# A change to a kernel

A Trainium2 kernel in Tile. Each change is traced through the code before it is run; then its result is given, and at the end why.

## The inputs

From the reference program:

~~~python
D_MODEL = 1024
BATCH = 1
SEQ = 256
DEPTH = 2
CHUNK = 64
N_MEM = 256
D_MIX = D_MODEL
D_GLA = D_MIX // 2
D_SGU = D_MIX - D_GLA
GLA_HEADS = 4
D_QK = D_GLA // 2
GLA_DK = D_QK // GLA_HEADS
GLA_DV = D_GLA // GLA_HEADS
GATE_RANK = 16
GATE_TEMP = 16.0
SGU_GROUPS = 4
SGU_BLOCK = 128
SGU_CH = D_SGU // SGU_GROUPS
XATTN_HEADS = 4
XATTN_DH = D_MODEL // XATTN_HEADS
N_EXPERTS = 16
N_EXPERT_GROUPS = 4
EXPERTS_PER_GROUP = N_EXPERTS // N_EXPERT_GROUPS
TOP_K = 2
D_EXPERT = D_MODEL // 2
DN_ALPHA = (2.0 * DEPTH) ** 0.25
DN_BETA = (8.0 * DEPTH) ** -0.25
LN_EPS = 1e-5
RMS_EPS = 1e-6
D_IN = 2 * D_QK + 2 * D_GLA + GATE_RANK + 2 * D_SGU
DEPTH_2 = 1
F32 = jnp.float32
EPS = 1e-6
PLE_DIM = 256
A_HEADS = 8
A_HEAD_DIM = 64
A_WIDTH = A_HEADS * A_HEAD_DIM
MOBA_BLOCK = 256
MOBA_TOPK = 3
MOBA_QCHUNK = 16
SSD_D_INNER = D_MODEL
SSD_HEAD_DIM = 64
SSD_HEADS = SSD_D_INNER // SSD_HEAD_DIM
SSD_GROUPS = 2
SSD_D_STATE = 128
SSD_CONV = 4
SSD_CHUNK = 256
MOE_GROUPS = 4
OFF_Q = 0
def setup_inputs(seed=0):
    out = dict(first_inputs(seed))
    for name, value in second_inputs(seed + 1).items():
        if name != "x":
            out[name + "_2"] = value
    return out
def setup_inputs(seed=0):
    import zlib
    import numpy as np
    out = dict(_drawn_inputs(seed))
    spreads = {}
    factors = {'d_skip_2': 5.133,
     'ssd_norm_g_2': 3.056,
     'ffn_norm_g_2': 2.682,
     'b_rg_2': 4.382,
     'b_re_2': 8.0,
     'final_norm_g_2': 2.857}
    for name, (base, spread) in spreads.items():
        noise = np.random.default_rng([zlib.crc32(name.encode()), seed]).standard_normal(out[name].shape)
        drawn = base * np.exp(spread * noise) if base else spread * noise
        out[name] = jnp.asarray(drawn.astype(out[name].dtype))
    for name, factor in factors.items():
        out[name] = (out[name] * factor).astype(out[name].dtype)
    return out
~~~

## The kernel

This version passes the check below. Parts that the changes do not touch are left out, as marked.

~~~python
from contextlib import nullcontext
import concourse.bass as bass
import concourse.tile as tile
from concourse import mybir
F32 = mybir.dt.float32
F32R = mybir.dt.float32r
I32 = mybir.dt.int32
BF16 = mybir.dt.bfloat16
AF = mybir.ActivationFunctionType
OP = mybir.AluOpType
AX = mybir.AxisListType
PSUM = bass.MemoryType.PSUM
T = 256
D = 1024
KT = D // 128
NE = 16
CAP = 64
ALPHA = 4.0 ** 0.25
NEG = -1.0e30
class Net:
    def __init__(self, tc, aps, cap=CAP, fallback=True, layers=2, bufs=(7, 6, 9, 2), flex=(4, 5, 4), late=2,
                 hp=("ln", "xm"), ao=1, plat=6, an=((2, 4), (3, 5), 3)):
        self.hp = hp
        self.ao = ao
        self.plat = plat
        self.an = an
        self.late = late
        self.flex = flex
        self.early = {}
        self.ready = {}
        self.due = []
        self.bufs = bufs
        self.layers = layers
        self.tc, self.nc, self.a = tc, tc.nc, aps
        self.cap = cap
        self.fallback = fallback
    def t8(self, name, shape=None, dtype=F32):
        return self.sb.tile(shape or [128, 2, 1024], dtype, tag="t8", name=name, bufs=self.NT8)
    def s2(self, name, shape, dtype=F32):
        return self.sb.tile(shape, dtype, tag="s2", name=name, bufs=6)
    def sm(self, name, shape, dtype=F32, bufs=2):
        return self.sb.tile(shape, dtype, tag=name, name=name, bufs=bufs)
    def const(self, name, shape, dtype=F32):
        return self.sb.tile(shape, dtype, tag="c_" + name, name=name, bufs=1)
    def acc(self, shape, name="acc"):
        return self.ps.tile(shape, F32, tag="y", name=name, bufs=4)
    def rp(self, shape, name="rp"):
        return self.ps.tile(shape, F32, tag="r", name=name, bufs=4)
    def mm(self, out, l, r, start, stop):
        return self.nc.tensor.matmul(out, lhsT=l, rhs=r, start=start, stop=stop, skip_group_check=True)
    def pin(self, ins):
        self.tc.keep_in_program_order(ins)
        return ins
    def mmp(self, *a):
        return self.pin(self.mm(*a))
    def flip(self, out, a):
        return self.pin(self.nc.tensor.transpose(out, a, self.ident))
    def tt(self, out, a, b, op):
        return self.nc.vector.tensor_tensor(out, a, b, op=op)
    def mul(self, out, a, b):
        return self.tt(out, a, b, OP.mult)
    def add(self, out, a, b):
        self.tt(out, a, b, OP.add)
    def stt(self, out, a, s, b, op0, op1, **k):
        return self.nc.vector.scalar_tensor_tensor(out, a, s, b, op0=op0, op1=op1, **k)
    def ts(self, out, a, s1, s2, op0, op1=None):
        if op1 is None:
            return self.nc.vector.tensor_scalar(out, a, s1, None, op0=op0)
        return self.nc.vector.tensor_scalar(out, a, s1, s2, op0=op0, op1=op1)
    def act(self, out, a, f, **k):
        return self.nc.scalar.activation(out, a, f, **k)
    def cp(self, out, a):
        return self.nc.scalar.activation(out, a, AF.Copy)
    def rsqrt(self, out, v, eps, scale=1.0, near=False):
        n = v.shape[-1]
        (self.nc.vector if near else self.nc.gpsimd).tensor_scalar(out, v, scale, eps, op0=OP.mult, op1=OP.add)
        self.nc.gpsimd.tensor_tensor(out, out, self.mhalf[:, :n], op=OP.pow)
    def bcast(self, ap1, n):
        return bass.AP(tensor=ap1.tensor, offset=ap1.offset, ap=[[0, 128], [1, n]])
    def setup(self):
        nc = self.nc
        self.ident = self.const("ident", [128, 128])
        self.mhalf = self.const("mhalf", [128, 16])
        d = self.jp = self.s2("jp", [128, 128])
        nc.gpsimd.iota(d, pattern=[[1, 128]], base=0, channel_multiplier=-1,
                       allow_small_or_imprecise_dtypes=True)
        self.ts(self.ident, d, 0.0, None, OP.is_equal)
        nc.vector.memset(self.mhalf, -0.5)
    def setup1(self):
# ... lines 90 to 93 left out
        self.half = self.const("half", [128, 2])
        self.iot = self.const("iot", [128, CAP])
        self.slot = self.const("slot", [128, 1])
        self.tri4 = self.const("tri4", [128, 4, 4])
        nc.vector.memset(self.ones, 1.0)
        self.upb = self.const("upb", [128, 128], BF16)
        self.ts(self.upb, d, 0.0, None, OP.is_gt)
        self.oneb = self.const("oneb", [128, 128], BF16)
        nc.vector.memset(self.oneb, 1.0)
        self.ts(self.upinc, d, 0.0, None, OP.is_ge)
        self.ts(self.later, d, 0.0, 1.0 / 16.0, OP.is_lt, OP.mult)
        nc.vector.memset(self.later[64:128, 0:64], 0.0)
        nc.vector.memset(self.half, 0.0)
        nc.vector.memset(self.half[0:64, 0:1], 1.0 / 16.0)
        nc.vector.memset(self.half[64:128, 1:2], 1.0 / 16.0)
        self.side = self.const("side", [128, 2])
        self.ts(self.side, self.half, 16.0, None, OP.mult)
        self.i2 = self.const("i2", [128, 64])
        self.add(self.i2, self.ident[:, 0:64], self.ident[:, 64:128])
        nc.gpsimd.iota(self.iot, pattern=[[1, CAP]], base=1, channel_multiplier=0,
                       allow_small_or_imprecise_dtypes=True)
        if self.cap < CAP:
            nc.vector.memset(self.iot[:, self.cap:], -1.0)
        scr = self.s2("scr", [128, 128])
        self.stt(scr[:, 0:64], self.i2, 1.0, self.iot, OP.mult, OP.mult, accum_out=self.slot)
        e = self.s2("e4", [128, 4, 4])
        nc.gpsimd.iota(e, pattern=[[-1, 4], [1, 4]], base=0, channel_multiplier=0,
                       allow_small_or_imprecise_dtypes=True)
        self.ts(self.tri4, e, 0.0, -1.0e-37, OP.is_lt, OP.mult)
    def load(self, W, k0, segs, nk=4):
        n = sum(s[1] for s in segs)
        raw = self.sb.tile([128, nk, n], F32, tag="raw", name="raw", bufs=self.NRAW)
        o = 0
        for c0, w in segs:
            self.tc.keep_in_program_order(self.nc.sync.dma_start(
                raw[:, :, o:o + w], W[k0 * 128:(k0 + nk) * 128, c0:c0 + w].rearrange("(k p) f -> p k f", p=128)))
            o += w
        return raw
    def piece(self, W, k0, segs, nk=4):
        key = W.tensor.name, W.offset, k0, segs[0][0]
        if key in self.ready:
            return self.ready.pop(key)
        raw = self.early.pop(key, None)
        if raw is None:
            raw = self.load(W, k0, segs, nk)
        n = raw.shape[-1]
        gr = self.GR if n <= 512 else 1
        out = []
        for j in range(0, nk, gr):
            hl = self.sb.tile([128, 2, gr, n], F32R, tag="hl", name="whl", bufs=self.NHL)
            self.split(hl[:, 0], hl[:, 1], raw[:, j:j + gr])
            out += [(hl[:, 0, i], hl[:, 1, i]) for i in range(gr)]
        return out
    def ahead(self, split, items):
        for i, (W, k0, segs, nk) in enumerate(items):
            key = W.tensor.name, W.offset, k0, segs[0][0]
            if i < split:
                self.ready[key] = self.piece(W, k0, segs, nk)
            else:
                self.early[key] = self.load(W, k0, segs, nk)
    def preload(self, i, Wg, Wu, Wd):
        n = self.flex[i]
        self.rooms = ["t8"] * n + ["raw"] * self.NRAW + ["hl"] * self.NHL + ["vec"]
        self.loaded = 0
        todo = [(w, e, h) for p in range(2) for w in (0, 1) for h in range(2) for e in (2 * p, 2 * p + 1)]
        self.experts = {}
        for key in todo[:self.NRAW + n]:
            self.experts[key] = self.expert_load((Wg, Wu, Wd), *key)
    def expert_load(self, W, w, e, h):
        if self.loaded < len(self.rooms):
            room = self.rooms[self.loaded]
        else:
            m = (self.loaded - len(self.rooms)) % (self.NRAW + self.NHL)
            room = "raw" if m < self.NRAW else "hl"
        self.loaded += 1
        k, f = (8, 512) if w < 2 else (4, 1024)
        n = {"raw": self.NRAW, "hl": self.NHL, "t8": self.NT8, "vec": 1}[room]
        raw = self.sb.tile([128, k // 2, f], F32, tag=room, name="we", bufs=n)
        self.tc.keep_in_program_order(self.nc.sync.dma_start(
            raw, W[w][e].rearrange("(p k) f -> p k f", k=k)[:, h * (k // 2):(h + 1) * (k // 2), :]))
        return raw
    def expert(self, W, w, e, h):
        key = w, e, h
        return self.experts.pop(key) if key in self.experts else self.expert_load(W, w, e, h)
    def split(self, hi, lo, src):
        self.cp(hi, src)
        return self.tt(lo, src, hi.bitcast(F32), OP.subtract)
    def urgent(self, what):
        return self.tc.high_priority() if what in self.hp else nullcontext()
    def after(self, ins):
        return self.tc.issue_after(ins) if ins else nullcontext()
    def proj(self, x, W, segs, tok=(), feat=(), kt=KT):
        xh, xl = x
        A = {(tt, i): self.acc([128, n]) for i, (c, n) in enumerate(tok) for tt in range(2)}
        Fp = [self.acc([128, 2, T], "facc") for _ in range((len(feat) + 1) // 2)]
        nk = min(kt, 4 if sum(s[1] for s in segs) <= 512 else 2)
        for kh in range(kt // nk):
# ... lines 191 to 211 left out
    def transpose_split(self, src, kt=KT, name="xT"):
        r = self.t8(name + "h", [128, kt, T], F32R), self.t8(name + "l", [128, kt, T], F32R)
        with self.urgent("ts"):
            for c in range(kt // 4):
                for tt in range(2):
                    self.turn(r, src, tt, c)
        return r
    def vec(self, aps):
        v = self.sb.tile([128, 2, D], F32, tag="vec", name="vec", bufs=1)
        for i, a in enumerate(aps):
            n = 1
            for s in a.shape:
                n *= s
            self.nc.gpsimd.dma_start(v[:, i, :n], self.bcast(a, n))
        return v
    def layer_norm(self, x, l, i, at_once=False):
        nc = self.nc
        v = self.vec([self.a["ln_g"][l, i], self.a["ln_b"][l, i]])
        r = self.t8("xTh", [128, KT, T], F32R), self.t8("xTl", [128, KT, T], F32R)
        gb = self.cols[:, 0, i], self.cols[:, 1, i]
        tmp = {}
        def part(tt, c, A):
            with self.urgent("ln"):
                return steps(tt, c, A)
        def steps(tt, c, A):
# ... lines 237 to 239 left out
            st = tmp[tt]
            with self.after(tmp.get("first")):
                if at_once:
                    self.stt(o[c], o[c], ALPHA, A, OP.mult, OP.add, accum_out=st[:, 0, c:c + 1])
                else:
                    self.stt(o[c], o[c], ALPHA, A, OP.mult, OP.add)
                    nc.vector.bn_stats(st[:, c, :], o[c])
            if c == 0:
                return
            mv = self.sm("mv", [128, 2])
            rs = self.sm("rs", [128, 1])
            if at_once:
                self.ts(mv[:, 0:1], st[:, 0, 0:1], st[:, 0, 1:2], -1.0 / D, OP.add, OP.mult)
                tmp["first"] = self.ts(mv[:, 1:2], mv[:, 0:1], 0.03125, None, OP.mult).ins
                ss = self.sm("ss", [128, 1])
                self.act(r[1][:, :, tt * 128:(tt + 1) * 128], x[:, tt, :].rearrange("p (a b) -> p a b", a=KT), AF.Square,
                         scale=0.03125, bias=mv[:, 1:2], accum_out=ss)
                self.rsqrt(rs, ss, 1e-5)
            else:
                nc.vector.bn_aggr(mv, st)
                self.rsqrt(rs, mv[:, 1:2], 1e-5)
            for c in range(2):
                self.ts(o[c], o[c], mv[:, 0:1], rs, OP.add if at_once else OP.subtract, OP.mult)
                self.turn(r, x, tt, c, gb)
            def rest():
                self.mul(x[:, tt, :], x[:, tt, :], v[:, 0, :])
                self.add(x[:, tt, :], x[:, tt, :], v[:, 1, :])
            self.due.append(rest)
        return part, r
    def before_moe(self, x, rw, v, mean, keep, got):
        nc = self.nc
        w, G, B, n = rw
        xs = [self.t8(i, None, F32R) for i in ("xsh", "xsl")]
        lg = self.sm("lg", [128, 40], bufs=1)[:, :2 * n].rearrange("p (t n) -> p t n", t=2)
        mv, q, st, rs, nr = {}, {}, {}, {}, {}
        def views(tt):
            z = x[:, tt, :] if mean else keep[:, tt, :]
            return [z] + [z.rearrange("p (j k) -> p k j", k=KT)] + \
                [i[:, tt, :].rearrange("p (k j) -> p k j", k=KT) for i in xs]
        def normal(tt):
            z = views(tt)[0]
            if mean:
                self.act(z, x[:, tt, :], AF.Identity, scale=rs[tt], bias=nr[tt])
            else:
                self.act(z, x[:, tt, :], AF.Copy, scale=rs[tt])
        def high(tt):
            _, z, h, _ = views(tt)
            return self.cp(h, z).ins
        def low(tt):
            _, z, h, o = views(tt)
            nc.gpsimd.tensor_tensor(o, z, h.bitcast(F32), op=OP.subtract)
        def finish(tt):
            self.mul(x[:, tt, :], x[:, tt, :], v[:, 0, :])
            self.add(x[:, tt, :], x[:, tt, :], v[:, 1, :])
        def part(tt, c, A):
            with self.urgent("bm"):
                return steps(tt, c, A)
        def steps(tt, c, A):
            o = x[:, tt, c * 512:(c + 1) * 512]
            if c == 0:
                st[tt] = self.sm("st", [128, 2, 6])
                q[tt] = self.acc([128, n], "q")
            if mean:
                self.stt(o, o, ALPHA, A, OP.mult, OP.add)
            else:
                self.stt(o, A, 0.5, o, OP.mult, OP.add)
            z = self.s2("zT", [128, 4, 128])
            p = self.rp([128, 4, 128], "trp")
            for j in range(4):
                kk = 4 * c + j
                nc.tensor.transpose(p[:, j, :], x[:, tt, kk * 128:(kk + 1) * 128], self.ident)
            self.cp(z, p)
            if mean:
                nc.vector.bn_stats(st[tt][:, c, :], o)
            for j in range(4):
                kk = 4 * c + j
                turned = self.mm(q[tt], z[:, j, :], w[:, kk, :], kk == 0, kk == KT - 1).ins
            if c == 0:
                if tt:
                    normal(0)
                    high(0)
                return
            rs[tt] = self.sm("rs", [128, 1])
            if mean:
                mv[tt] = self.sm("mv", [128, 2])
                nc.vector.bn_aggr(mv[tt], st[tt])
                self.rsqrt(rs[tt], mv[tt][:, 1:2], 1e-5, near=True)
            else:
                ss = self.sm("ss", [128, 1])
                self.act(xs[1][:, tt, :], x[:, tt, :], AF.Square, scale=0.03125, accum_out=ss)
                self.rsqrt(rs[tt], ss, 1e-6, near=True)
            p = q[tt]
            if mean:
                g = self.sm("lgt", [128, n])
                self.stt(g, G, mv[tt][:, 0:1], p, OP.mult, OP.add)
                p = g
                nr[tt] = self.sm("nr", [128, 1])
                self.stt(nr[tt], mv[tt][:, 0:1], -1.0, rs[tt], OP.mult, OP.mult)
            self.stt(lg[:, tt, :], p, rs[tt], B, OP.mult, OP.add)
            if tt == 0:
                return turned
            low(0)
            normal(1)
        def second(exp):
            with self.after(exp):
                h = high(1)
            low(1)
            if exp:
                with self.after(h):
                    self.warm()
        got.extend((lg, xs, second, (lambda: [finish(t) for t in range(2)]) if mean else None))
        return part
    def gain_cols(self, g, b=None):
        c = self.sm("gc", [128, 2, KT], bufs=1)
        for i, a in enumerate((g, b)):
            if a is not None:
                self.nc.gpsimd.dma_start(c[:, i, :], a.rearrange("(p k) -> p k", k=KT))
        return c[:, 0], c[:, 1] if b is not None else None
    def norm_cols(self, l):
        r = self.s2("lnr", [48, 128])
        for i, n in enumerate(("ln_g", "ln_b")):
            self.nc.gpsimd.dma_start(r[24 * i:24 * i + 24], self.a[n][l].rearrange("n (k p) -> (n k) p", p=128))
        p = self.rp([128, 48], "lnp")
        self.nc.tensor.transpose(p, r, self.ident[0:48, 0:48])
        c = self.sm("lnc", [128, 2, 3, KT], bufs=1)
        self.cp(c, p.rearrange("p (a n k) -> p a n k", a=2, n=3))
        return c
    def turn(self, r, x, tt, c, gb=None):
        p = self.rp([128, 4, 128], "trp")
        for j in range(4):
            kk = 4 * c + j
            last = self.nc.tensor.transpose(p[:, j, :], x[:, tt, kk * 128:(kk + 1) * 128], self.ident)
        o = [t[:, 4 * c:4 * c + 4, tt * 128:(tt + 1) * 128] for t in r]
        if gb:
            t = self.s2("t32", [128, 4, 128])
            for j in range(4):
                g, b = (v[:, 4 * c + j:4 * c + j + 1] for v in gb)
                if j % 2:
                    self.ts(t[:, j, :], p[:, j, :], g, b, OP.mult, OP.add)
                else:
                    self.act(t[:, j, :], p[:, j, :], AF.Identity, scale=g, bias=b)
            self.anchor = self.split(o[0], o[1], t).ins
        elif len(o) == 2:
            self.split(o[0], o[1], p)
        else:
            return last.ins, self.cp(o[0], p).ins
    def rms_norm(self, x, g, out, v=None, tts=(0, 1)):
        if v is None:
            v = self.vec([g])
        for tt in tts:
            ss = self.sm("ss", [128, 1])
            o = out[:, tt, :]
            self.act(o, x[:, tt, :], AF.Square, accum_out=ss)
            rs = self.sm("rs", [128, 1])
            self.rsqrt(rs, ss, 1e-6, 1.0 / D)
            self.stt(o, x[:, tt, :], rs, v[:, 0, :], OP.mult, OP.mult)
        return out
    def proj_full(self, x, W, done, meanwhile=None):
        A = {(tt, c): self.acc([128, 512]) for tt in range(2) for c in range(2)}
        last, early = [None] * 5, None
        for k0 in (0, 4):
            w = [self.piece(W, k0, [(c * 512, 512)]) for c in range(2)]
            if k0 and meanwhile:
                meanwhile()
            for i in range(4):
                tt, c = (i // 2, i % 2) if k0 else (i % 2, i // 2)
                for j, (hi, lo) in enumerate(w[c]):
                    kk, s = k0 + j, slice(tt * 128, (tt + 1) * 128)
                    with self.after(last[i] if kk >= KT - self.late else None):
                        self.mm(A[tt, c], x[0][:, kk, s], hi, kk == 0, False)
                        self.mm(A[tt, c], x[0][:, kk, s], lo, False, False)
                        m = self.mm(A[tt, c], x[1][:, kk, s], hi, False, kk == KT - 1)
                if k0:
                    last[i + 1] = m.ins
                    r = done(tt, c, A[tt, c])
                    if i == 1 and r:
                        early = r
                    if i == 2 and early:
                        last[3] = early
    def flush(self):
        for f in self.due:
            with self.tc.issue_after(self.anchor):
                f()
        self.due = []
    def mixer1(self, xT, l, mid=None):
        nc, a = self.nc, self.a
        W = a["w_in"][l]
        ws = self.s2("ws", [128, 4, 128])
        nc.gpsimd.dma_start(ws, a["w_s"][l].rearrange("g t s -> t g s"))
        bs = self.sm("bs", [128, 4], bufs=1)
        nc.gpsimd.dma_start(bs, a["b_s"][l].rearrange("g t -> t g"))
        v2 = self.sb.tile([128, 4, 512], F32, tag="vec", name="v2", bufs=1)
        wa, al = v2[0:17, 3, 0:256], v2[0:17, 3, 256:512]
        nc.gpsimd.dma_start(wa[0:16], a["w_a2"][l])
        nc.gpsimd.dma_start(wa[16:17], a["b_a"][l:l + 1, :])
        for i, n in enumerate(("gla_norm_g", "sgu_ln_g", "sgu_ln_b")):
            nc.gpsimd.dma_start(v2[:, i, :], self.bcast(a[n][l], 512))
        y = self.t8("y")
        A, Fp = self.proj(xT, W, [(0, 512), (1536, 16)], tok=[(256, 272)], feat=[0, 128])
# ... lines 439 to 442 left out
        for tt in range(2):
# ... lines 444 to 447 left out
        for tt in range(2):
# ... lines 449 to 451 left out
        for tt in range(2):
# ... lines 453 to 458 left out
        self.act(na, na, AF.Ln, bias=1.0)
        self.stt(zz, zz, 0.0, na, OP.min, OP.subtract)
        pd = self.rp([128, 2, 256], "pd")
        for tt in range(2):
# ... lines 463 to 472 left out
        A, _ = self.proj(xT, W, [(512, 512)], tok=[(0, 512)])
        vr = self.t8("vr")
        for tt in range(2):
            self.cp(vr[:, tt, 0:512], A[tt, 0])
        self.flush()
        A, _ = self.proj(xT, W, [(1024, 512)], tok=[(0, 512)])
        for tt in range(2):
# ... lines 480 to 483 left out
        for i, c0 in enumerate((2064, 1552)):
            A, _ = self.proj(xT, W, [(c0, 512)], tok=[(0, 512)])
# ... lines 486 to 502 left out
        S = self.sb.tile([128, 2, 2, 128], F32, tag="m", name="S", bufs=1)
# ... lines 504 to 536 left out
        wsT = self.sb.tile([128, 4, 128], F32, tag="m", name="wsT", bufs=1)
# ... lines 538 to 542 left out
        for tt in range(2):
# ... lines 544 to 550 left out
    def mem_load(self):
        mem = self.t8("mem")
        self.nc.gpsimd.dma_start(mem, self.a["mem"][0].rearrange("(t p) d -> p t d", p=128))
        return mem
    def mem_T(self, mem=None):
        if mem is None:
            mem = self.t8("mem")
            self.nc.sync.dma_start(mem, self.a["mem"][0].rearrange("(t p) d -> p t d", p=128))
        return self.transpose_split(mem, name="mT")
    def mem_k(self, mT, l):
        kT = self.t8("kT", [128, 8, T])
        def step(c):
            _, Fp = self.proj(mT, self.a["wk_x"][l], [(c * 512, 512)], feat=[0, 128, 256, 384])
            for i in range(2):
                self.cp(kT[:, 4 * c + 2 * i:4 * c + 2 * i + 2, :], Fp[i])
        return kT, step
    def mem_v(self, mT, l):
        v = self.t8("v")
        def step(c):
            A, _ = self.proj(mT, self.a["wv_x"][l], [(c * 512, 512)], tok=[(0, 512)])
            for tt in range(2):
                self.cp(v[:, tt, c * 512:(c + 1) * 512], A[tt, 0])
        return v, step
    def xattn(self, xT, kv, l, after, meanwhile):
        nc, a = self.nc, self.a
        kT, v = kv[:2]
# ... lines 577 to 579 left out
        def query(c):
            _, Fp = self.proj(xT, a["wq_x"][l], [(c * 512, 512)], feat=[0, 128, 256, 384])
            with self.urgent("xq"):
                for i in range(2):
                    self.cp(qT[:, 4 * c + 2 * i:4 * c + 2 * i + 2, :], Fp[i])
# ... lines 585 to 629 left out
    def router_weights(self, parts, name=None):
        nc = self.nc
        n = sum(p[0].shape[-1] for p in parts)
        w = self.const(name, [128, KT, n]) if name else self.s2("rw", [128, KT, n])
        bias = self.sm("rb%d" % n, [128, n], bufs=1)
        o = 0
        for wp, bp in parts:
            k = wp.shape[-1]
            nc.gpsimd.dma_start(w[:, :, o:o + k], wp.rearrange("(k p) f -> p k f", p=128))
            nc.gpsimd.dma_start(bias[:, o:o + k], self.bcast(bp, k))
            o += k
        return w, bias, n
    def fold(self, rw, g, b=None):
        nc = self.nc
        w, bias, n = rw
        gw = self.sm("gw", [128, KT, 20], bufs=1)[:, :, :n]
        self.mul(gw, w, g[:, :, None].to_broadcast([128, KT, n]))
        if b is None:
            return gw, None, bias, n
        bw = self.s2("bw", [128, KT, n])
        self.mul(bw, w, b[:, :, None].to_broadcast([128, KT, n]))
# ... lines 651 to 654 left out
        c = self.sm("gwc", [128, 2, n], bufs=1)
        self.ts(c[:, 0, :], p[:, 0, :], -1.0, None, OP.mult)
        self.add(c[:, 1, :], p[:, 1, :], bias)
        return gw, c[:, 0, :], c[:, 1, :], n
    def rank4(self, v, g, name):
        me = v[:, :, :, None].to_broadcast([128, g, 4, 4])
        ot = v[:, :, None, :].to_broadcast([128, g, 4, 4])
        d, c = self.s2("rkd", [128, g, 4, 4]), self.s2("rkc", [128, g, 4, 4], BF16)
        self.tt(d, ot, me, OP.subtract)
        self.tt(c, d, self.tri4[:, None, :, :].to_broadcast([128, g, 4, 4]), OP.is_gt)
        r = self.sm(name, [128, g, 4], bufs=1)
        self.nc.vector.tensor_reduce(r, c, axis=AX.X, op=OP.add)
        return r
    def best(self, v, e):
        g, n = v.shape[1:]
        m = self.sm("bmx", [128, 16])[:, :g]
        self.nc.vector.tensor_reduce(m, v, axis=AX.X, op=OP.max)
        self.tt(e, v, m[:, :, None].to_broadcast([128, g, n]), OP.subtract)
        return self.act(e, e, AF.Exp).ins
    def warm(self):
        self.act(self.sm("warm", [128, 1], bufs=1), self.mhalf[:, 0:1], AF.Silu)
    def route1(self, lg):
        e = self.sm("re", [128, 40], bufs=1)[:, :32].rearrange("p (t n) -> p t n", t=2)
        exp = self.best(lg, e)
        e8 = e.rearrange("p t (g e) -> p (t g) e", e=4)
        rk = self.rank4(lg.rearrange("p t (g e) -> p (t g) e", e=4), 8, "rk")
        m = self.sm("m8", [128, 8, 4], bufs=1)
        self.stt(m, rk, 2.0, e8, OP.is_lt, OP.mult)
# ... lines 683 to 685 left out
        gs = self.sm("gsel", [128, 2, 4])
        self.ts(gs, gr, 0.0, None, OP.is_equal)
        g8 = gs.rearrange("p t g -> p (t g)")[:, :, None].to_broadcast([128, 8, 4])
        sel = self.sm("sel", [128, 2, 16], BF16)
        self.stt(sel.rearrange("p t (g e) -> p (t g) e", e=4), rk, 2.0, g8, OP.is_lt, OP.mult)
        def weights():
            gate = self.sm("gate", [128, 2, 16], bufs=1)
            self.mul(gate, sel, e)
            den = self.sm("den", [128, 2])
            self.nc.vector.tensor_reduce(den, gate, axis=AX.X, op=OP.add)
            self.nc.vector.reciprocal(den, den)
            self.mul(gate, gate, den[:, :, None].to_broadcast([128, 2, 16]))
            return gate
        return sel, weights, exp
    def route2(self, lg):
        v = lg.rearrange("p t (g e) -> p (t g) e", e=4)
        rk = self.rank4(v, 10, "rk2").rearrange("p (t g) e -> p t g e", t=2)
        gs = self.sm("gsel", [128, 2, 4])
        self.ts(gs, rk[:, :, 0, :], 0.0, None, OP.is_equal)
        sel = self.sm("sel", [128, 2, 16], BF16)
        for tt in range(2):
            self.stt(sel[:, tt, :].rearrange("p (g e) -> p g e", e=4), rk[:, tt, 1:5, :], 2.0,
                     gs[:, tt, :, None].to_broadcast([128, 4, 4]), OP.is_lt, OP.mult)
        def weights():
            e = self.sm("re", [128, 40], bufs=1).rearrange("p (t n) -> p t n", t=2)
            with self.after(self.best(v, e.rearrange("p t (g e) -> p (t g) e", e=4))):
                self.warm()
            pw = self.sm("pw", [128, 2])
            self.nc.vector.tensor_reduce(pw, e[:, :, 0:4], axis=AX.X, op=OP.add)
            gate = self.sm("gate", [128, 2, 16], bufs=1)
            self.mul(gate, sel, e[:, :, 4:20])
            den = self.sm("den", [128, 2])
            self.nc.vector.tensor_reduce(den, gate, axis=AX.X, op=OP.add)
            self.mul(den, den, pw)
            self.nc.vector.reciprocal(den, den)
            self.mul(gate, gate, den[:, :, None].to_broadcast([128, 2, 16]))
            return gate
        return sel, weights, None
    def moe(self, lg, xs, second, finish, gc, route, Wg, Wu, Wd, fill, source):
        nc = self.nc
        gain, offset = gc
        W = Wg, Wu, Wd
        with self.urgent("rt"):
            sel, weights, exp = route(lg)
        second(exp)
        pp = self.rp([128, 2, 16], "pp")
        self.mm(pp[:, 0, :], self.upb, sel[:, 0, :], True, True)
        self.mm(pp[:, 1, :], self.oneb, sel[:, 0, :], True, False)
        self.mm(pp[:, 1, :], self.upb, sel[:, 1, :], False, True)
        pos = self.sm("pos", [128, 2, 16], bufs=1)
        self.stt(pos, pp, 1.0, sel, OP.add, OP.mult)
        Dm = self.t8("Dm", [128, 2, 16, 64], F32R)
        def slots(e, n, tts=slice(0, 2)):
            m = tts.stop - tts.start
            return self.tt(Dm[:, tts, e:e + n, :], self.iot[:, None, None, :].to_broadcast([128, m, n, 64]),
                    pos[:, tts, e:e + n, None].to_broadcast([128, m, n, 64]), OP.is_equal)
        XG = {}
        def gather(e, ks):
            if e >= NE:
                return
            if e not in XG:
                XG[e] = self.t8("XG", [128, KT, 4, 64])
            with self.urgent("ga"):
                ps = {k: self.rp([128, 2, 4, 64], "gath") for k in ks}
                for i in range(2):
                    for k, p in ps.items():
                        for kk in (k, k + 1):
                            for tt in range(2):
                                self.mmp(p[:, kk - k], xs[i][:, tt, kk * 128:(kk + 1) * 128], Dm[:, tt, e:e + 4, :],
                                         tt == 0 and i == 0 and kk == k, tt == 1 and i == 1)
                for k, p in ps.items():
                    for kk in (k, k + 1):
                        o, g = XG[e][:, kk], gain[:, kk:kk + 1]
                        if offset is None:
                            if kk % 2:
                                self.ts(o, p[:, kk - k], g, None, OP.mult)
                            else:
                                self.act(o, p[:, kk - k], AF.Copy, scale=g)
                        elif kk % 2:
                            self.ts(o, p[:, kk - k], g, offset[:, kk:kk + 1], OP.mult, OP.add)
                        else:
                            self.act(o, p[:, kk - k], AF.Identity, scale=g, bias=offset[:, kk:kk + 1])
        slots(0, 4, slice(0, 1))
        slots(0, 4, slice(1, 2))
        gather(0, (0, 2, 4, 6))
        for e in (4, 8, 12):
            last = slots(e, 4)
        gate = weights()
        if finish:
            with self.after(last.ins):
                finish()
        over = None
        if self.fallback:
            pp = self.rp([128, 16], "cnt")
            for tt in range(2):
                self.mm(pp, self.oneb, sel[:, tt, :], tt == 0, tt == 1)
            cm = self.sm("cm", [128, 1])
            nc.vector.tensor_reduce(cm, pp, axis=AX.X, op=OP.max)
            flag = self.sm("flag", [128, 1], I32)
            go = self.sm("go", [128, 2, 16], bufs=1)
            self.stt(go, pos, float(self.cap), gate, OP.is_gt, OP.mult)
            over = (flag, go)
        fill("head")
        gsl = self.sm("gsl", [128, 8])
        Y = {(tt, c): self.acc([128, 512], "ysum") for tt in range(2) for c in range(2)}
# ... lines 791 to 803 left out
        def up(i, w):
            p = self.rp([128, 512], "gu")
            g = XG[i // 2 * 4]
            for h in range(2):
                ws = [self.expert(W, w, 2 * i + s, h) for s in range(2)]
                for j in range(4):
                    kk = 4 * h + j
                    for s in range(2):
                        self.mmp(p[64 * s:64 * s + 64], g[:, kk, 2 * (i % 2) + s, :], ws[s][:, j, :],
                                 kk == 0, kk == KT - 1)
            return p
        H, DT, PS = {}, {}, {}
        def middle(pg, pu):
            t = self.t8("mid", [128, 3, 512])
            sg, h = t[:, 0], t[:, 1].rearrange("p (j q) -> p j q", j=4)
            self.act(sg, pg, AF.Silu)
            self.mul(h.rearrange("p j q -> p q j"), sg.rearrange("p (q j) -> p q j", j=4),
                     pu.rearrange("p (q j) -> p q j", j=4))
            return h, t[:, 2].rearrange("p (j q) -> p j q", j=4)
        def turned(i, h):
            pt = self.rp([128, 4, 128], "gut")
            for j in range(4):
                self.flip(pt[:, j, :], h[0][:, j, :])
            H[i] = h[1]
            self.cp(H[i], pt)
        def rows(i):
            with self.urgent("rows"):
                p = self.rp([128, 2, T], "dtp")
                for s in range(2):
                    for tt in range(2):
                        self.flip(p[:, s, tt * 128:(tt + 1) * 128],
                                  pos[:, tt, 2 * i + s:2 * i + s + 1].to_broadcast([128, 128]))
                DT[i] = self.s2("DT", [128, T], F32R)
                for s in range(2):
                    h = slice(64 * s, 64 * s + 64)
                    self.ts(DT[i][h], p[h, s], self.slot[h], None, OP.is_equal)
        def down(i, apart=False):
            h = H.pop(i)
            ps = [self.rp([128, 512], "dn") for _ in range(2)]
            ws = {(s, jh): self.expert(W, 2, 2 * i + s, jh) for jh in range(2) for s in range(2)}
            todo = [(f, c) for c in range(2) for f in range(4)] if apart else \
                [(f, c) for f in range(4) for c in range(2)]
            for f, c in todo:
                for s in range(2):
                    self.mmp(ps[c][64 * s:64 * s + 64], h[:, f, 64 * s:64 * s + 64],
                             ws[s, f // 2][:, f % 2, c * 512:(c + 1) * 512], f == 0, f == 3)
            PS[i] = []
            with self.urgent("dn"):
                room = self.t8("dd", [128, 2, 2, 512], F32R) if apart else None
                for c, p in enumerate(ps):
                    dh, dl = (room[:, c, 0], room[:, c, 1]) if apart else \
                        (self.s2(n, [128, 512], F32R) for n in ("dh", "dl"))
                    self.act(dh, p, AF.Copy, scale=gsl[:, i:i + 1])
                    self.stt(dl, p, gsl[:, i:i + 1], dh.bitcast(F32), OP.mult, OP.subtract)
                    PS[i].append((dh, dl))
        def spread(i):
            for c, parts in enumerate(PS.pop(i)):
                for tt in range(2):
                    for j, d in enumerate(parts):
                        self.mmp(Y[tt, c], DT[i][:, tt * 128:(tt + 1) * 128], d, i == 0 and j == 0,
                                 i == NE // 2 - 1 and j == 1)
        last = NE // 2 - 1
# ... lines 866 to 889 left out
    def overflow(self, over, Y, source, Wg, Wu, Wd):
# ... lines 891 to 895 left out
        with tc.If(rv > 0):
# ... lines 897 to 907 left out
            with tc.For_i(0, NE) as e:
# ... lines 909 to 911 left out
                for i, W in enumerate((Wg, Wu)):
                    A = [self.rp([128, 512], "facc") for _ in range(2)]
# ... lines 914 to 939 left out
    def setup2(self):
# ... lines 941 to 956 left out
        self.dist = dist = self.sb.tile([128, 384], F32, tag="m", name="dist", bufs=1)
# ... lines 958 to 964 left out
    def attention(self, qk, v):
# ... lines 966 to 982 left out
        def mix(h, e):
            with self.urgent("am"):
                pt = self.rp([128, 3, 128], "apt")
                for i in range(3):
                    nc.tensor.transpose(pt[:, i, :], e[:, i * 128:(i + 1) * 128], self.ident)
                pT = self.s2("apT", [128, 3, 128])
                self.cp(pT, pt)
                self.mm(po[0][:, h, :], pT[:, 0, :], v[:, 0, h * 64:(h + 1) * 64], True, True)
                self.mm(po[1][:, h, :], pT[:, 1, :], v[:, 0, h * 64:(h + 1) * 64], True, False)
                self.mm(po[1][:, h, :], pT[:, 2, :], v[:, 1, h * 64:(h + 1) * 64], False, True)
        e = [scores(0), scores(1)]
        def steps(hs):
            if not po:
                po.extend(self.acc([128, 8, 64], "po") for _ in range(2))
            for h in hs:
                mix(h, e.pop(0))
                if h < 6:
                    e.append(scores(h + 2))
        def finish():
            with self.urgent("af"):
                nc.vector.reciprocal(sm, sm)
                o = self.t8("ao", [128, 2, 512])
                for tt in range(2):
                    self.mul(o[:, tt, :].rearrange("p (h d) -> p h d", h=8), po[tt],
                             sm[:, tt, :, None].to_broadcast([128, 8, 64]))
            return self.transpose_split(o, kt=4, name="oT")
        return steps, finish
    def ssd(self, xs, bc, zs, dt):
# ... lines 1011 to 1031 left out
        Y = []
# ... lines 1033 to 1074 left out
    def mixer2(self, x, hT, after, meanwhile):
        nc, a = self.nc, self.a
        W = a["w_in_2"][0]
        A, _ = self.proj(hT, W, [(1024, 512)], tok=[(0, 512)])
# ... lines 1079 to 1083 left out
        rs, half = ([rx[:, i + tt:i + tt + 1] for tt in range(2)] for i in (0, 2))
        for tt in range(2):
# ... lines 1086 to 1090 left out
        for tt in range(2):
# ... lines 1092 to 1095 left out
        for tt in range(2):
# ... lines 1097 to 1119 left out
        steps, finish = self.attention(qk, v)
# ... lines 1121 to 1127 left out
        A, _ = self.proj(hT, W, [(1536, 512), (4096, 16)], tok=[(0, 512), (512, 16)])
        dt = self.sm("dt", [128, 2, 16], bufs=1)
        dn = self.s2("dn", [128, 2, 16])
        for tt in range(2):
            self.stt(dt[:, tt, :], A[tt, 1], rs[tt], self.hv[:, 0, :], OP.mult, OP.add)
            self.act(zs[:, tt, 0:512], A[tt, 0], AF.Silu, scale=rs[tt])
        xs = self.t8("xs")
# ... lines 1135 to 1142 left out
        self.act(dn, dn, AF.Ln, bias=1.0)
        self.stt(dt, dt, 0.0, dn, OP.max, OP.add)
        A, _ = self.proj(hT, W, [(2048, 512)], tok=[(0, 512)])
        for tt in range(2):
# ... lines 1147 to 1149 left out
        def gates(g, c0, c):
            A, _ = self.proj(hT, W, [(c0 + c * 512, 512)], tok=[(0, 512)])
            for tt in range(2):
                self.act(g[:, tt, c * 512:(c + 1) * 512], A[tt, 0], AF.Tanh, scale=half[tt])
        u, heads = self.ssd(xs, bc, zs, dt)
        todo = [(ga, 4112, 0), (ga, 4112, 1), (gb, 5136, 0), (gb, 5136, 1)]
# ... lines 1156 to 1160 left out
        for c in range(2):
            A, _ = self.proj(oT, a["w_out_a_2"][0], [(c * 512, 512)], tok=[(0, 512)], kt=4)
# ... lines 1163 to 1166 left out
        for c in range(2):
            A, _ = self.proj(uT, a["w_out_b_2"][0], [(c * 512, 512)], tok=[(0, 512)])
# ... lines 1169 to 1174 left out
    def ple_load(self):
        o = self.t8("ple")
        self.nc.gpsimd.dma_start(o[:, 0, 0:512].rearrange("p (t d) -> p t d", t=2),
                                 self.a["p_2"][0, 0].rearrange("(t p) d -> p t d", p=128))
        return o
    def ple_turn(self, o):
        pt = o[:, 0, 0:512].rearrange("p (t d) -> p t d", t=2)
        t = self.t8("pT", [128, 2, 2, T], F32R)
        hi, lo = t[:, 0], t[:, 1]
        p = self.rp([128, 2, T], "ptp")
        for j in range(2):
            for tt in range(2):
                self.nc.tensor.transpose(p[:, j, tt * 128:(tt + 1) * 128], pt[:, tt, j * 128:(j + 1) * 128], self.ident)
        self.split(hi, lo, p)
        return hi, lo
    def ple_proj(self, hi, lo, o):
        for c in range(2):
            w = self.piece(self.a["w_ple_proj_2"][0], 0, [(c * 512, 512)], 2)
            ps = [self.rp([128, 512], "plp") for _ in range(2)]
            for tt, p in enumerate(ps):
                for kk, (h, l) in enumerate(w):
                    s = slice(tt * 128, (tt + 1) * 128)
                    self.mm(p, hi[:, kk, s], h, kk == 0, False)
                    self.mm(p, hi[:, kk, s], l, False, False)
                    self.mm(p, lo[:, kk, s], h, False, kk == 1)
            for tt, p in enumerate(ps):
                self.cp(o[:, tt, c * 512:(c + 1) * 512], p)
# ... lines 1202 to 1205 left out
        for tt in range(2):
# ... lines 1207 to 1211 left out
        def part(tt, c, A):
            g = self.s2("pg8", [128, 512])
            s = slice(c * 512, (c + 1) * 512)
            self.act(g, A, AF.Sigmoid)
            self.mul(ple[:, tt, s], ple[:, tt, s], g)
            self.add(ple[:, tt, s], ple[:, tt, s], x[:, tt, s])
            if c:
                self.rms_norm(ple, None, out, v, (tt,))
        self.proj_full(xT, a["w_ple_gate_2"][0], part)
        return out
    def run(self, out, upto=None):
        tc = self.tc
        self.NRAW, self.NHL, self.NT8, self.GR = self.bufs
        with tc.tile_pool(name="sb", bufs=1) as self.sb, \
                tc.tile_pool(name="ps", bufs=1, space=PSUM) as self.ps:
            r = self.body(upto)
            o = out[0].rearrange("(t p) d -> p t d", p=128)
            for tt in range(2):
                self.nc.sync.dma_start(o[:, tt, :], r[:, tt, :])
    def body(self, upto):
        nc, a = self.nc, self.a
        x = self.const("x", [128, 2, D])
        for tt in range(2):
# ... lines 1235 to 1239 left out
        for l in range(self.layers):
            def mid():
                nonlocal mT
                mT = self.mem_T()
# ... lines 1244 to 1257 left out
            yT = self.transpose_split(y, name="yT")
            if l + 1 == self.layers:
                self.setup2()
            part, xT0 = self.layer_norm(x, l, 0)
# ... lines 1262 to 1268 left out
            rw = self.fold(rw1, self.cols[:, 0, 1], self.cols[:, 1, 1])
            v_ = self.vec([a["ln_g"][l, 1], a["ln_b"][l, 1]])
            gc = self.gain_cols(a["ln_g"][l, 1], a["ln_b"][l, 1])
            got = []
            def after():
                return self.before_moe(x, rw, v_, True, None, got)
            self.xattn(xT0, (k, v), l, after, lambda: self.preload(l, a["w_gate"][l], a["w_up"][l], a["w_down"][l]))
            if upto == ("x2", l):
                return x
            def fill(where):
                nonlocal k, v, vs
                if where == "next":
                    if l + 1 < self.layers:
                        W, V = a["w_in"][l + 1], a["wv_x"][1]
                        items = [(V, 0, [(0, 512)], 4), (V, 4, [(0, 512)], 4)]
                        self.ahead(self.an[0][0], (items + [(W, k0, [(0, 512), (1536, 16)], 2) for k0 in (0, 2, 4, 6)])[:self.an[0][1]])
                    else:
                        W = a["w_in_2"][0]
                        self.ahead(self.an[1][0], [(W, k0, [(c0, 512)], 4) for c0 in (1024, 0, 512) for k0 in (0, 4)][:self.an[1][1]])
                if l:
                    return
                if where == "head":
                    k = k1
                if where == 6:
                    self.mem1 = self.mem_load()
                if where == 7:
                    self.mT1 = self.mem_T(self.mem1)
                if where == "tail":
                    v, vs = self.mem_v(self.mT1, 1)
                    vs(0)
            Y = self.moe(*got, gc, self.route1, a["w_gate"][l], a["w_up"][l], a["w_down"][l], fill, x)
            fill("tail")
            part, xT = self.layer_norm(x, l, 2, l + self.ao > 1)
            for tt in range(2):
                for c in range(2):
                    part(tt, c, Y[tt, c])
            if upto == ("x3", l):
                self.flush()
                return x
        got = []
        def after():
            rw = self.router_weights([(a["w_rg_2"][0], a["b_rg_2"][0]), (a["w_re_2"][0], a["b_re_2"][0])])
            rw = self.fold(rw, self.cw[:, 60:68])
            v = None
            self.gc = self.gain_cols(a["ffn_norm_g_2"][0])
            return self.before_moe(x, rw, v, False, self.t8("h2"), got)
        self.mixer2(x, xT, after, lambda: self.preload(2, a["w_gate_2"][0], a["w_up_2"][0], a["w_down_2"][0]))
        if upto == "m2":
            return x
        def hidden():
            return self.rms_norm(x, a["ffn_norm_g_2"][0], self.t8("h2"))
        ple = None
        def fill(where):
            nonlocal ple
            if where == "head":
                ple = self.ple_load()
            if where == 0:
                ple = self.ple_turn(ple) + (ple,)
            if where == self.plat:
                self.ple_proj(*ple)
            if where == "next":
                self.ahead(self.an[2], [(a["w_ple_gate_2"][0], k0, [(c0, 512)], 4) for k0 in (0, 4) for c0 in (0, 512)])
        Y = self.moe(*got, self.gc, self.route2, a["w_gate_2"][0], a["w_up_2"][0], a["w_down_2"][0], fill, hidden)
        return self.tail(x, Y, ple[2])
_INS = ['x', 'mem', 'w_in', 'w_a2', 'b_a', 'gla_norm_g', 'w_s', 'b_s', 'sgu_ln_g', 'sgu_ln_b', 'w_out',
        'wq_x', 'wk_x', 'wv_x', 'wo_x', 'w_router', 'b_router', 'w_gate', 'w_up', 'w_down', 'ln_g', 'ln_b',
        'p_2', 'mix_norm_g_2', 'w_in_2', 'conv_w_2', 'conv_b_2', 'dt_bias_2', 'a_log_2', 'd_skip_2',
        'ssd_norm_g_2', 'w_out_a_2', 'w_out_b_2', 'w_out_2', 'ffn_norm_g_2', 'w_rg_2', 'b_rg_2', 'w_re_2',
        'b_re_2', 'w_gate_2', 'w_up_2', 'w_down_2', 'w_ple_proj_2', 'w_ple_gate_2', 'final_norm_g_2']
def kernel(**inputs):
    import numpy as _np
    import concourse.bacc as _bacc
# ... lines 1341 to 1343 left out
    nc = _bacc.Bacc("TRN2", target_bir_lowering=False, num_devices=1, dynamic_dma_scratch_size=8192)
    arrays, aps = {}, {}
    for name in _INS:
        a = _np.ascontiguousarray(inputs[name])
        arrays[f"in_{name}_dram"] = a
        aps[name] = nc.dram_tensor(f"in_{name}_dram", a.shape, _mybir.dt.from_np(a.dtype),
                                   kind="ExternalInput").ap()
    out = nc.dram_tensor("out_0_dram", (1, T, D), F32, kind="ExternalOutput").ap()
    with _tile.TileContext(nc, schedule_with_timeline_sim=True) as tc:
        Net(tc, aps).run(out)
    r = _run(nc, [arrays], core_ids=[0])
    return r.results[0]["out_0_dram"]
~~~

## The check

Each version is built for the chip and then run in the instruction-level simulator with its race detector on. The run must end, and the outputs must be finite and agree with the reference within bounds. A version can fail by a data race, a semaphore race, a deadlock, NaN or inf, wrong values, a read of memory that it has not written, or a refusal by the build. The simulator fills memory that was never written with NaN and refuses most reads of bytes that still belong to an earlier tile. Tile gives a tile its slot at its first write; tiles of one tag take their slots in the order in which the code first writes them, while other ready work may be reordered; a deadlock over slots is found when the kernel is built. The race detector takes semaphore waits and drains, with what follows from them, as order. Queue order serves between TensorE's matmuls and transposes, except in the row-tile case below; on another engine it does not order a compute instruction's write after an earlier compute instruction's read, whatever the distance. It also counts as data races, when nothing orders them, two engines on one PSUM bank and 32-partition quadrant, reads included; two matmuls from different row tiles of one tiling mode into one bank and quadrant; and two Pool instructions in which different Q7 cores both read or both write the same 16 partitions, the cores being counted from each operand's start partition. A wait on an engine's compute instruction covers its earlier compute instructions. Most reads of SBUF or PSUM bytes last written under another tensor's name are refused, padding included.

## Change 1, to the kernel above

~~~diff
--- before.py
+++ after.py
@@ -18,8 +18,8 @@
 ALPHA = 4.0 ** 0.25
 NEG = -1.0e30
 class Net:
-    def __init__(self, tc, aps, cap=CAP, fallback=True, layers=2, bufs=(7, 6, 9, 2), flex=(4, 5, 4), late=2,
-                 hp=("ln", "xm"), ao=1, plat=6, an=((2, 4), (3, 5), 3)):
+    def __init__(self, tc, aps, cap=CAP, fallback=True, layers=2, bufs=(7, 6, 9, 2), flex=(1, 2, 1), late=2,
+                 hp=("ln", "xm"), ao=1, plat=7, an=((0, 4), (0, 5), 0)):
         self.hp = hp
         self.ao = ao
         self.plat = plat
@@ -152,19 +152,17 @@
             else:
                 self.early[key] = self.load(W, k0, segs, nk)
     def preload(self, i, Wg, Wu, Wd):
-        n = self.flex[i]
-        self.rooms = ["t8"] * n + ["raw"] * self.NRAW + ["hl"] * self.NHL + ["vec"]
+        r, t = self.NRAW, self.flex[i]
+        self.rooms = ["raw"] * 2 + ["t8"] + ["raw"] * 4 + ["t8"] + ["raw"] * (r - 6) + ["hl"] * self.NHL + ["t8"] * (1 + t)
+        self.round = ["raw"] * 3 + ["vec"] + ["raw"] * (r - 3) + ["hl"] * self.NHL + ["t8"] * t
         self.loaded = 0
         todo = [(w, e, h) for p in range(2) for w in (0, 1) for h in range(2) for e in (2 * p, 2 * p + 1)]
         self.experts = {}
-        for key in todo[:self.NRAW + n]:
+        for key in todo[:r + 2]:
             self.experts[key] = self.expert_load((Wg, Wu, Wd), *key)
     def expert_load(self, W, w, e, h):
-        if self.loaded < len(self.rooms):
-            room = self.rooms[self.loaded]
-        else:
-            m = (self.loaded - len(self.rooms)) % (self.NRAW + self.NHL)
-            room = "raw" if m < self.NRAW else "hl"
+        i = self.loaded
+        room = self.rooms[i] if i < len(self.rooms) else self.round[(i - len(self.rooms)) % len(self.round)]
         self.loaded += 1
         k, f = (8, 512) if w < 2 else (4, 1024)
         n = {"raw": self.NRAW, "hl": self.NHL, "t8": self.NT8, "vec": 1}[room]
@@ -254,10 +252,10 @@
                 ss = self.sm("ss", [128, 1])
                 self.act(r[1][:, :, tt * 128:(tt + 1) * 128], x[:, tt, :].rearrange("p (a b) -> p a b", a=KT), AF.Square,
                          scale=0.03125, bias=mv[:, 1:2], accum_out=ss)
-                self.rsqrt(rs, ss, 1e-5)
+                self.rsqrt(rs, ss, 1e-5, near=True)
             else:
                 nc.vector.bn_aggr(mv, st)
-                self.rsqrt(rs, mv[:, 1:2], 1e-5)
+                self.rsqrt(rs, mv[:, 1:2], 1e-5, near=True)
             for c in range(2):
                 self.ts(o[c], o[c], mv[:, 0:1], rs, OP.add if at_once else OP.subtract, OP.mult)
                 self.turn(r, x, tt, c, gb)
@@ -287,7 +285,7 @@
             return self.cp(h, z).ins
         def low(tt):
             _, z, h, o = views(tt)
-            nc.gpsimd.tensor_tensor(o, z, h.bitcast(F32), op=OP.subtract)
+            self.tt(o, z, h.bitcast(F32), OP.subtract)
         def finish(tt):
             self.mul(x[:, tt, :], x[:, tt, :], v[:, 0, :])
             self.add(x[:, tt, :], x[:, tt, :], v[:, 1, :])
@@ -318,6 +316,7 @@
                 if tt:
                     normal(0)
                     high(0)
+                    low(0)
                 return
             rs[tt] = self.sm("rs", [128, 1])
             if mean:
@@ -338,16 +337,14 @@
             self.stt(lg[:, tt, :], p, rs[tt], B, OP.mult, OP.add)
             if tt == 0:
                 return turned
-            low(0)
             normal(1)
         def second(exp):
             with self.after(exp):
                 h = high(1)
-            low(1)
             if exp:
                 with self.after(h):
                     self.warm()
-        got.extend((lg, xs, second, (lambda: [finish(t) for t in range(2)]) if mean else None))
+        got.extend((lg, xs, (second, lambda: low(1)), (lambda: [finish(t) for t in range(2)]) if mean else None))
         return part
     def gain_cols(self, g, b=None):
         c = self.sm("gc", [128, 2, KT], bufs=1)
@@ -727,7 +724,7 @@
         W = Wg, Wu, Wd
         with self.urgent("rt"):
             sel, weights, exp = route(lg)
-        second(exp)
+        second[0](exp)
         pp = self.rp([128, 2, 16], "pp")
         self.mm(pp[:, 0, :], self.upb, sel[:, 0, :], True, True)
         self.mm(pp[:, 1, :], self.oneb, sel[:, 0, :], True, False)
@@ -756,20 +753,21 @@
                 for k, p in ps.items():
                     for kk in (k, k + 1):
                         o, g = XG[e][:, kk], gain[:, kk:kk + 1]
-                        if offset is None:
-                            if kk % 2:
-                                self.ts(o, p[:, kk - k], g, None, OP.mult)
-                            else:
-                                self.act(o, p[:, kk - k], AF.Copy, scale=g)
-                        elif kk % 2:
-                            self.ts(o, p[:, kk - k], g, offset[:, kk:kk + 1], OP.mult, OP.add)
+                        b = None if offset is None else offset[:, kk:kk + 1]
+                        if kk % 2:
+                            last = self.ts(o, p[:, kk - k], g, b, OP.mult, None if b is None else OP.add)
                         else:
-                            self.act(o, p[:, kk - k], AF.Identity, scale=g, bias=offset[:, kk:kk + 1])
+                            self.act(o, p[:, kk - k], AF.Copy if b is None else AF.Identity, scale=g,
+                                     **({} if b is None else {"bias": b}))
+            return last
         slots(0, 4, slice(0, 1))
-        slots(0, 4, slice(1, 2))
-        gather(0, (0, 2, 4, 6))
-        for e in (4, 8, 12):
-            last = slots(e, 4)
+        first = slots(0, 4, slice(1, 2)).ins
+        with self.after(first):
+            second[1]()
+        last = gather(0, (0, 2, 4, 6))
+        with self.after(first):
+            for e in (4, 8, 12):
+                slots(e, 4)
         gate = weights()
         if finish:
             with self.after(last.ins):
@@ -1320,9 +1318,9 @@
         ple = None
         def fill(where):
             nonlocal ple
-            if where == "head":
+            if where == 5:
                 ple = self.ple_load()
-            if where == 0:
+            if where == 6:
                 ple = self.ple_turn(ple) + (ple,)
             if where == self.plat:
                 self.ple_proj(*ple)
~~~

### Trace

1. The hunks, in order.
 - `__init__`: `flex` (1, 2, 1), `plat=7`, `an` splits 0.
 - `preload`, `expert_load`: new `rooms` and `round` over tags raw (7), hl (6), t8 (9), vec (1).
 - `layer_norm`: `near=True` in both `rsqrt` calls.
 - `low`: Pool to Vector. `low(0)` moves to step (1, 0), and `low(1)` into a lambda in a tuple.
 - `moe`: `second[0](exp)`; `gather` merges branches and returns `last`; the `first` edge; slots 4, 8, 12 after `gather(0)`.
 - `fill` in the second MoE: ple at 5, 6 and 7.

2. The Python names. `got.extend` still adds four items, so `moe(*got, gc, ...)` binds `second` to the tuple. `second[0](exp)` and `second[1]()` match it. In `gather`, `last` is a local of the nested function, set on every odd `kk`; `ks` (0, 2, 4, 6) sets it. The early `return` gives None only for `e >= NE`, and `gather(0, ...)` is the call whose result is kept. `last.ins` is used under `if finish`, and `ts` returns the instruction. These bind correctly.

3. The merged evacuation. With `offset` None, `ts(o, p, g, None, OP.mult, None)` takes the one-operation branch, and `act` gets `AF.Copy` with `scale=g`, as before. With an offset, the vector form gets mult then add and the scalar form gets Identity with `bias=b`. VectorE reads one PSUM tensor input plus [128, 1] scalars from SBUF, and the Trainium skill's PSUM page does not count pointer scalars against the one-PSUM-input limit.

4. `low` on VectorE: `self.tt(o, z, h.bitcast(F32), OP.subtract)`. Both inputs are in SBUF and start at partition 0, so the different-quadrant hang of the Trainium skill's VectorE page cannot arise. The output is an F32R tile, as `split` already writes from VectorE. Legal.

5. Is `low(0)` now too early? `proj_full` at k0=4 calls `done` as (0,0), (0,1), (1,0), (1,1). At (0,1) `rs[0]` and, with `mean`, `nr[0]` are written. Without `mean`, the Square writes `xs[1][:, 0, :]` as scratch at (0,1). At (1,0) come `normal(0)`, `high(0)`, `low(0)`, so `low` overwrites the scratch later in program order and reads a `z` and an `h` already written. The Square of tile 1 touches `xs[1][:, 1, :]`, which is disjoint from it.

6. Is `low(1)` too late? `finish`, which overwrites `x` when `mean`, stands further down, so the write after read is seen by Tile. `first` depends on `pos`, hence on `pp`, `sel` and `lg`; none of these needs `low(1)`. The new edge from `low(1)` to `first` therefore closes no cycle. Inside route1 the body is partly left out, but it receives only `lg`.

7. Slots 4 to 12. They write `Dm[:, :, 4:16, :]`; `gather(0)` reads `Dm[:, tt, 0:4, :]`. The gathers for 4, 8 and 12 come in the left-out loop, after them in program order. `finish` hangs on the last `ts` of `gather(0)`, which hangs on `xs`. Neither waits on `finish`, so there is no loop.

8. `near=True`: the affine part of the variance goes to VectorE, then Pool does the pow in place. It is a cross-engine pair within one tile `rs`, and Tile sets the wait. One Pool instruction fewer runs beside it, so Q7 conflicts do not grow. `st` and `mv` precede it in code.

9. The rooms, by number. `rooms` is raw, raw, t8, raw×4, t8, raw, hl×6, then t8×(1+t). That is 9 + 6 + 1 + t: 17 entries for t=1 and 18 for t=2. `todo[:9]` takes indices 0 to 8: all eight up pieces of pair 0 and the first of pair 1. The t8 ones are indices 2 and 7, both consumed in `up(0, ...)`. Preload formerly took 4 or 5 t8 slots there, so pressure before the MoE falls. The `todo` order (w, h, e) is the order of `up`. Sizes: [128, 4, 512] and [128, 2, 1024] F32 are 8192 bytes, the t8 and vec size.

10. Later t8 loads: does the count exceed 9? An expert tile lives in code order from `self.expert` to the end of its `up` or `down`. Suppose the order is up(1) before down(0). Then up(1) takes indices 9 to 15, with 15 in t8; down(0) takes 16 to 19, one t8 for t=1 and two (16, 17) for t=2. Other holders: xsh, xsl, Dm, XG of this and the next group, and two mids make 7. In layer 0 `k1` also stays, which gives 8 + 1 = 9. Layer 1 holds no next k: 7 + 2 = 9. The second MoE: `h2` is last read by `low(1)`, so 7 + 1 = 8. These reach 9 but do not exceed it. Lines 866 to 889 are left out, so the exact interleaving is not confirmed.

11. The middle trips and the last. `round` for t=1 is raw×3, vec, raw×4, hl×6, t8: one t8 in fifteen loads, so one trip meets at most one. For t=2, indices 32 and 33 are adjacent, two at most. At the end xs and Dm are no longer needed by gathers. In layer 0, k1, mem, two mT, the last XG, two mids, dd and one expert make 9; mem itself ends when mT is written.

12. The vec room first appears at index 16 + t + 3 = 19 + t. In layers 0 and 1 it waits for `v_`, which `finish` releases; `finish` needs only `gather(0)` and no later load. There the next `self.vec` comes in `layer_norm` after the experts. The sync queue is not caught behind it.

13. `ahead` with split 0 puts every item in `early`: 4, 5 and 4 raw tiles of 7, each popped by `piece` under the same key. At least two raw slots remain for other loads, and the hl slots that pre-split pieces held are free. `ple_proj` needs two raw in turn and fits.

14. The ple stages. `ple_load` at 5, `ple_turn` at 6, then `ple_proj` at 7 unpacks (hi, lo, o). `o` is overwritten by four copies after the transposes read it; all [2, 1024] columns are written before `tail`. XG for experts 12 to 15 must be gathered before pair 6, when xs and Dm end, so the slots exist. The call `fill(5)` sits in left-out lines; 6 and 7 are used by passing code.

15. Weighing. No race or unwritten read was found. The riskiest new access is the t8 expert load in the steady loop beside xs, Dm, two XG and two mids; the count of 9 against NT8 = 9 closes it, with the interleaving unseen. A slot deadlock would be the first failure if that count were one short. The forecast is a pass.

Verdict before the run: it passes the check (chance of passing: 79 in 100).

### Result

The version passed the check.

## Why change 1 passed

A near version deadlocked:

~~~text
DeadlockException: Deadlock detected!
Tile we_9168 (needed by I-9169, InstDMACopy from kernel.py::170) is waiting for a slot of tag 't8' of pool 'sb' (bufs=9); all of that tag's slots are held by Dm_8777, XG_8877, XG_9120, mid_9025, mid_9157, pT_8952, ple_8853, xsh_8538, xsl_8539.
If the tiles on a line above must be live at the same time, raise bufs= for their tag or give some of them another tag.
  line 1350, in kernel: with _tile.TileContext(nc, schedule_with_timeline_sim=True) as tc:
~~~

From that version to this one:

~~~diff
--- before.py
+++ after.py
@@ -20,5 +20,5 @@
 class Net:
     def __init__(self, tc, aps, cap=CAP, fallback=True, layers=2, bufs=(7, 6, 9, 2), flex=(1, 2, 1), late=2,
-                 hp=("ln", "xm"), ao=1, plat=6, an=((0, 4), (0, 5), 0)):
+                 hp=("ln", "xm"), ao=1, plat=7, an=((0, 4), (0, 5), 0)):
         self.hp = hp
         self.ao = ao
@@ -1319,7 +1319,7 @@
         def fill(where):
             nonlocal ple
-            if where == "head":
+            if where == 5:
                 ple = self.ple_load()
-            if where == 0:
+            if where == 6:
                 ple = self.ple_turn(ple) + (ple,)
             if where == self.plat:
~~~

The easiest place to break is a `t8` expert load in the second MoE. The new `rooms` end in `["t8"] * (1 + t)` and `round` ends in `["t8"] * t`, so with `flex` 1 the load at index 15 and the next one ask for `t8` while pairs run. The running stages already hold up to seven: `xsh`, `xsl`, `Dm`, two `XG`, two `mid`.

The near version took `ple` at "head" and `pT` at 0, and kept `pT` until `plat` 6 and `ple` on into `tail`. Its message lists exactly those seven plus `pT_8952` and `ple_8853`: nine of nine, none left for `we_9168`. Which load index that is, the message does not say; the low id numbers of `pT` and `ple` fit early allocation.

Here `if where == 5:` and `if where == 6:` start these lifetimes late, so the early `t8` loads find a slot.

The kernel before the change also used "head" and 0, but was protected: its `t8` rooms all lay in the preload, and later loads used `hl`, `vec` once and `raw`, never `t8`. The deciding rule, that a tile waits for a free slot of its tag's `bufs=9`, is the message's.

On a chip. No chip run of this version is shown, and a pass in the simulator leaves that open.

The trace in hindsight. Step 10 decided it: its seven holders are the seven non-ple tiles the message lists. Its second-MoE count, "so 7 + 1 = 8", fits the early loads but is incomplete for the later ones: it leaves out `ple`, live from 5. If all seven holders were still live there, `ple` and one expert tile would make 9, and `pT` from 6 would make 10. Step 14 partly supplies that, placing the end of `xs` and `Dm` before pair 6, but this rests on left-out lines, as do the interleaving in step 10 and the list in step 11. The trace treated the ple move as a detail and did not see that the moved stages make room for the new loads. The pass settles the slot doubt for this build. The room indices (15, 16, 17; 32, 33; 19 + t) recount correctly.

To carry over. When a change sends more loads into a shared tag during a loop, count that tag's holders over every side stage alive there, and where they would exceed `bufs=`, first write long-lived side tiles after the peak, raise `bufs=` or give some of them another tag.
